# A change to a kernel

A Trainium2 kernel in raw Bass. Each change is traced through the code before it is run; then its result is given, and at the end why.

## The inputs

From the reference program:

~~~python
D_MODEL = 1024
BATCH = 1
SEQ = 1024
DEPTH = 1
DEC_BATCH = 1
DEC_SEQ = 64
PAST_LEN = 2048
CHUNK = 64
NH_A = 4
D_A = 1024
DH_A = D_A // NH_A
D_B = 1024
CONV_W = 31
D_FF = 2816
FFN_CONV_W = 3
EPS = 1e-6
SPLITS = [D_A, 2 * D_A, 3 * D_A, 4 * D_A, 4 * D_A + NH_A, 4 * D_A + 2 * NH_A, 4 * D_A + 2 * NH_A + 2 * D_B]
N_IN = 4 * D_A + 2 * NH_A + 2 * D_B + 2 * D_MODEL
kernel_name = 'mlstm_conformer_hybrid_stream'
_drawn_inputs = setup_inputs
def setup_inputs(seed: int = 0) -> dict:
    key = jax.random.key(seed)
    ks = jax.random.split(key, 32)
    nrm = jax.random.normal
    f32 = jnp.float32
    def gain(k, shape):
        return 1.0 + 0.05 * nrm(k, shape, f32)
    return {
        'x_prompt': nrm(ks[0], (BATCH, SEQ, D_MODEL), f32),
        'x_sample': nrm(ks[1], (DEC_BATCH, DEC_SEQ, D_MODEL), f32),
        'state_mlstm_C': 0.05 * nrm(ks[2], (DEPTH, DEC_BATCH, NH_A, DH_A, DH_A), f32),
        'state_mlstm_n': 0.1 * nrm(ks[3], (DEPTH, DEC_BATCH, NH_A, DH_A), f32),
        'state_mlstm_m': jax.random.uniform(ks[4], (DEPTH, DEC_BATCH, NH_A), f32, 0.0, 2.0),
        'cache_conv': 0.5 * nrm(ks[5], (DEPTH, DEC_BATCH, CONV_W - 1, D_B), f32),
        'cache_ffn_conv': nrm(ks[6], (DEPTH, DEC_BATCH, FFN_CONV_W - 1, 2 * D_FF), f32),
        'norm_mix_pre': gain(ks[7], (DEPTH, D_MODEL)),
        'norm_mix_post': gain(ks[8], (DEPTH, D_MODEL)),
        'norm_ffn_pre': gain(ks[9], (DEPTH, D_MODEL)),
        'norm_ffn_post': gain(ks[10], (DEPTH, D_MODEL)),
        'w_in': nrm(ks[11], (DEPTH, D_MODEL, N_IN), f32) * D_MODEL ** -0.5,
        'b_i': 0.1 * nrm(ks[12], (DEPTH, NH_A), f32),
        'b_f': jnp.linspace(3.0, 6.0, NH_A, dtype=f32)[None, :] + 0.1 * nrm(ks[13], (DEPTH, NH_A), f32),
        'mlstm_norm': gain(ks[14], (DEPTH, D_A)),
        'w_proj_a': nrm(ks[15], (DEPTH, D_A, D_MODEL), f32) * D_A ** -0.5,
        'conv_dw': nrm(ks[16], (DEPTH, CONV_W, D_B), f32) * CONV_W ** -0.5,
        'conv_b': 0.02 * nrm(ks[17], (DEPTH, D_B), f32),
        'conv_ln_g': gain(ks[18], (DEPTH, D_B)),
        'conv_ln_b': 0.02 * nrm(ks[19], (DEPTH, D_B), f32),
        'w_proj_b': nrm(ks[20], (DEPTH, D_B, D_MODEL), f32) * D_B ** -0.5,
        'b_proj_b': 0.02 * nrm(ks[21], (DEPTH, D_MODEL), f32),
        'b_merge': 0.1 * nrm(ks[22], (DEPTH, 2 * D_MODEL), f32),
        'w_out': nrm(ks[23], (DEPTH, D_MODEL, D_MODEL), f32) * D_MODEL ** -0.5,
        'w_up': nrm(ks[24], (DEPTH, D_MODEL, 2 * D_FF), f32) * D_MODEL ** -0.5,
        'ffn_dw': nrm(ks[25], (DEPTH, FFN_CONV_W, 2 * D_FF), f32) * FFN_CONV_W ** -0.5,
        'ffn_dw_b': 0.02 * nrm(ks[26], (DEPTH, 2 * D_FF), f32),
        'w_down': nrm(ks[27], (DEPTH, D_FF, D_MODEL), f32) * D_FF ** -0.5,
    }
def setup_inputs(seed=0):
    import zlib
    import numpy as np
    out = dict(_drawn_inputs(seed))
    spreads = {}
    factors = {'conv_ln_b': 4.615, 'ffn_dw_b': 3.501}
    for name, (base, spread) in spreads.items():
        noise = np.random.default_rng([zlib.crc32(name.encode()), seed]).standard_normal(out[name].shape)
        drawn = base * np.exp(spread * noise) if base else spread * noise
        out[name] = __import__('jax').numpy.asarray(drawn.astype(out[name].dtype))
    for name, factor in factors.items():
        out[name] = (out[name] * factor).astype(out[name].dtype)
    return out
~~~

## The kernel

This version passes the check below. Parts that the changes do not touch are left out, as marked.

~~~python
from contextlib import ExitStack
import concourse.bass as bass
from concourse import mybir
F32 = mybir.dt.float32
F32R = mybir.dt.float32r
ALU = mybir.AluOpType
ACT = mybir.ActivationFunctionType
P = 128
D = 1024
KB = D // P
SEQ, DEC = 1024, 64
S0 = SEQ
T = S0 + DEC
# ... lines 14 to 42 left out
def cut(c, at=0):
# ... lines 44 to 87 left out
def wslot(n):
    return n % 3 if n < N_A else (n + 2) % 3
def ring_free(n):
    on_ring = [prod for prod in POS if aslot(NB - 1, prod) in ((2 * wslot(n) + 2) % 6, (2 * wslot(n) + 3) % 6)]
# ... lines 92 to 108 left out
    for r, at in enumerate(WSLOTS):
# ... lines 110 to 122 left out
def cols_of(s):
    t, c = SLOTS[s]
    return xcut(c) if t in START else cut(c)
def width(s):
    return cols_of(s).stop - cols_of(s).start
# ... lines 128 to 136 left out
def step_at(s, after):
    if s not in NTH_FULL:
        return None
    return STEP_IN.get(NTH_FULL[s] - after)
# ... lines 141 to 188 left out
C_HI = (12, 14, 0, 2, 4, 6, 8, 10)
# ... lines 190 to 192 left out
N_WO = 3
# ... lines 194 to 202 left out
def pcut(p, at=0):
# ... lines 204 to 232 left out
DH_W = FB // 2 * P
# ... lines 234 to 236 left out
N_G = 30
# ... lines 238 to 249 left out
def build(nc, x, wts, wdn, par, gate_par, c_in, conv_halo, ffn_halo, y_out, c_out, m_out,
# ... lines 251 to 280 left out
    rx = Room(at_rx)("rx", [P, 2 * KB, T], F32R)
# ... lines 282 to 285 left out
    fraw, flo, fhi = [], [], []
    for s in range(3):
        flo.append(Room(room.at)(f"flo{s}", [P, 1024], F32R))
        fraw.append(room(f"fraw{s}", [P, 1024]))
        fhi.append(room(f"fhi{s}", [P, 1024], F32R))
# ... lines 291 to 301 left out
    room.at = max(room.at, at_dead + 8 * XP[0][1])
# ... lines 303 to 416 left out
    for at in (at_rz, at_rz + 8 * blk, at_s, at_s + 4 * blk, at_rz + 4 * blk, at_rz + 12 * blk):
# ... lines 418 to 424 left out
    with ExitStack() as ctx:
# ... lines 426 to 459 left out
        g4_t = sem("g4_t")
        gt_set = sem("gt_set")
# ... lines 462 to 476 left out
        kv_copied = sem("kv_copied")
# ... lines 478 to 558 left out
        def _(sp):
            def weights(n):
                at = n if n < N_RING else n + KB - N_WO
                sp.dma_start(fraw[wslot(n)][:, :], wts[at]).then_inc(w_in[n % 3], 16)
            def load_x(c):
                for h in range(2):
                    rows = slice(KB + 4 * h, KB + 4 * h + 4)
                    sp.dma_start(fx[:, rows, xcut(c)], x[:, 4 * h:4 * h + 4, xcut(c)]).then_inc(x_in[2 * c + h if c < 2 else c + 2], 16)
# ... lines 567 to 635 left out
            def load_head(h):
                if h == 1:
                    sp.wait_ge(gt_set, 5)
# ... lines 639 to 644 left out
            def pairs():
                for i, (kind, k) in enumerate(PAIRS_B):
# ... lines 647 to 667 left out
                    else:
# ... lines 669 to 672 left out
                        sp.dma_start(rx[:, 0:4, HALF:T].bitcast(F32), scr_b12[0]).then_inc(const_in, 16)
                        sp.dma_start(rx[:, KB:KB + 4, HALF:T].bitcast(F32), scr_b12[1]).then_inc(const_in, 16)
# ... lines 675 to 697 left out
            for s, ((kind, k), c) in enumerate(SLOTS):
                i = step_at(s, 1)
                if i is not None and i + 2 < len(STEPS):
# ... lines 701 to 711 left out
                if s == 3 * XN:
                    sp.wait_ge(const_in, 32)
                    sp.wait_ge(x_lo, 2 * XN)
                    sp.dma_start(scr_b12[0], rx[:, 0:4, HALF:T].bitcast(F32)).then_inc(const_in, 16)
                    sp.dma_start(scr_b12[1], rx[:, KB:KB + 4, HALF:T].bitcast(F32)).then_inc(const_in, 16)
# ... lines 717 to 754 left out
                i = step_at(s, 2)
                if i is not None and STEPS[i][1] == NCHUNK - 1:
                    sp.wait_ge(cupd, 2 * i + 2)
                    sp.dma_start(c_out[0][:, STEPS[i][0]], cb[0][:, :, :]).then_inc(cp_out, 16)
                i = step_at(s, 4)
                if i is not None:
# ... lines 761 to 765 left out
                i = step_at(s, 2)
# ... lines 767 to 770 left out
                if i is not None and STEPS[i][1] == NSTEP - 1 and STEPS[i][0] < 2:
                    load_head(STEPS[i][0] + 2)
                i = step_at(s, 1)
                if i is not None:
# ... lines 775 to 854 left out
            def down_weights(n, h):
                cols = slice(h * DH_W, (h + 1) * DH_W)
                sp.dma_start(draw[n % 2][:, cols], wdn[n % KB][:, cols]).then_inc((a_in, w_in)[h][n % 2], 16)
# ... lines 858 to 926 left out
        def _(pool):
            pool.memset(ones[:, :], 1.0).then_inc(const_set, 1)
            pool.memset(csum[:, :], 0.0).then_inc(const_set, 1)
            pool.memset(eps[:, 0:1], EPS).then_inc(const_set, 1)
            pool.memset(eps[:, 1:2], -0.5).then_inc(const_set, 1)
            pool.memset(ident[:, :], 0.0).then_inc(const_set, 1)
            pool.memset(mask[:, :], 0.0).then_inc(const_set, 1)
            for s in range(2):
                pool.memset(glub[s][:, 0:HALO], 0.0).then_inc(const_set, 1)
            pool.memset(drow[:, :], 0.0).then_inc(const_set, 1)
            pool.wait_ge(const_set, 9)
            pool.affine_select(out=ident[:, :], in_=ident[:, :], compare_op=ALU.not_equal, fill=1.0,
                               base=0, pattern=[[-1, P]], channel_multiplier=1).then_inc(const_set, 1)
            pool.affine_select(out=mask[:, :], in_=mask[:, :], compare_op=ALU.is_ge, fill=-1e30,
                               base=0, pattern=[[1, L]], channel_multiplier=-1).then_inc(const_set, 1)
            def a_rest(i, prod):
                s = aslot(i, prod)
                t, half = {2: (0, 1), 4: (1, 1)}[prod]
                pool.wait_ge(w_hi, a_at(i, -prod))
                pool.dma_start(alo[s][:, :], wts[W_B + 2 * i + t][:, 512 * half:512 * half + 512], accum_op=ALU.add)\
                    .then_inc(a_acc[prod], 16)
            def first_sum(i):
                pool.wait_ge(a_s1, 16 * (i + 1))
                pool.dma_start(araw[aslot(i, 5)][:, :], wts[W_B + 2 * i + 1][:, 512:1024], accum_op=ALU.add).then_inc(a_s1_sum, 16)
            def add_sum(j):
                pool.wait_ge(c_sto[j % 2], 32 * (j // 2 + 1))
                if j == 1:
                    pool.wait_ge(csum_set, 1)
                else:
                    pool.wait_ge(csum_in, 32 * (j - 1))
                pool.dma_start(csum[:, 0:SEQ], scr_c[j][:, 0:SEQ], accum_op=ALU.add).then_inc(csum_in, 16)
                pool.dma_start(csum[:, AS0:AW], scr_c[j][:, SEQ:T], accum_op=ALU.add).then_inc(csum_in, 16)
            for i in range(NB):
                first_sum(i)
                a_rest(i, 2), a_rest(i, 4)
                for j in range(1, KB - 1):
                    if STORE_PAIR.get(j) == i - 1:
                        add_sum(j)
            pool.wait_ge(grp_done, b_at(NB - 1, 3, 1))
            pool.memset(g4[:, :], 0.0).then_inc(const_set, 1)
            pool.memset(row3[0:NH, :], 1.0).then_inc(const_set, 1)
            for s in range(2):
                pool.memset(vt[s][:, DH:VW], 1.0).then_inc(const_set, 1)
            pool.wait_ge(const_set, 15)
            pool.memset(row3[0:NH, 0:SEQ:L], 0.0).then_inc(const_set, 1)
            pool.memset(row3[0:NH, S0:S0 + 1], 0.0).then_inc(const_set, 1)
            def whole(n):
                pool.dma_start(fhi[wslot(n)][:, :], wts[n]).then_inc(w_cast, 16)
            def rest(n):
                pool.wait_ge(w_hi, hi_of(n))
                pool.dma_start(flo[wslot(n)][:, :], wts[n], accum_op=ALU.add).then_inc(w_acc[n % 2], 16)
            tile = 0
            for s in range(NS):
                i = step_at(s, 1)
                if i is not None:
                    p = i % 2
                    pool.wait_ge(dsm, 2 * i + 2)
                    pool.tensor_tensor(sm[p][:, 2:3], sm[p][:, 1:2], eps[:, 1:2], ALU.pow).then_inc(rs_set, 1)
                for j, at in STORE_SLOT.items():
                    if s == at + 2 and j < KB - 1:
                        add_sum(j)
                if s == S_B + 1:
                    for j in range(1, KB - 1):
                        if STORE_PAIR.get(j) == NB - 1:
                            add_sum(j)
                if is_last(s) and SLOTS[s][0][0] not in ("mu", "var"):
                    tile += 1
                    if N_BY_DVE <= tile + 1 < N_IN:
                        rest(tile + 1)
                    if N_BY_DVE <= tile + 2 < N_IN:
                        pool.wait_ge(grp_done, done(s))
                        whole(tile + 2)
            pool.wait_ge(grp_done, N_UP)
            pool.wait_ge(x1_out[0], 32)
            pool.wait_ge(hn32, 3 * KB)
            for u in (ub0[0], ub0[1], ub1):
# ... lines 1003 to 1009 stand in the diff
                        pe.wait_ge(*rows(k))
# ... lines 1011 to 1018 stand in the diff
                for h in range(2):
                    pe.wait_ge(x_hi, h + 1)
                    for k in range(4 * h, 4 * h + 4):
                        w = slice(k * P, (k + 1) * P)
                        pe.matmul(b, hi[:, w], rx[:, k, xcut(0)], start=(k == 0), stop=False)
                        pe.matmul(b, lo[:, w], rx[:, k, xcut(0)], start=False, stop=False)
                for h in range(2):
                    pe.wait_ge(x_lo, h + 1)
                    for k in range(4 * h, 4 * h + 4):
                        w = slice(k * P, (k + 1) * P)
                        mm = pe.matmul(b, hi[:, w], rx[:, KB + k, xcut(0)], start=False, stop=(k == KB - 1))
                mm.then_inc(grp_done, 1)
            pe.wait_ge(const_set, 2)
            def sum_x(c):
                if c < 2:
                    for k in range(KB):
                        if (c, k) == (0, 4):
                            pe.wait_ge(xsq_dve, 1)
                        elif k % 4 == 0:
                            pe.wait_ge(xsq_set, 2 * c + k // 4 if c else 1)
                        mm = pe.matmul(bank(2 + c, 0, XW), ones[:, :], xsq[c][:, k, :], start=(k == 0), stop=(k == KB - 1))
                else:
                    pe.wait_ge(xsum, 2 * c - 2)
                    pe.matmul(bank(2 + c, 0, XW), ones[:, :], xsq[c % 2][:, 0, :], start=True, stop=False)
                    mm = pe.matmul(bank(2 + c, 0, XW), ones[:, :], xsq[c % 2][:, 1, :], start=False, stop=True)
                mm.then_inc(x_ms, 1)
            def warm(times):
                for _ in range(times):
                    pe.matmul(bank(7), ones[:, :], csum[:, 0:512], start=True, stop=True)
            def gate_turn():
                pe.wait_ge(c12_set, 2 * NB)
                pe.wait_ge(c11_set, 2 * NB)
                pe.wait_ge(c21_set, 2 * NB)
                pe.wait_ge(const_set, 17)
                pe.wait_ge(gate_act, 6)
                pe.wait_ge(gate_dve, 14)
                for j in range(NSTEP):
                    mm = pe.transpose(bank(5, 0, 1536)[:, j * P:(j + 1) * P], g4[:, step_cols(j)], ident[:, :])
                mm.then_inc(g4_t, 1)
            def scores(i):
# ... lines 1059 to 1066 stand in the diff
                elif j == 0:
                    pe.wait_ge(qk_in, 64 + 96 * h)
                if i:
                    pe.wait_ge(kv_copied, 2 * i)
                    pe.wait_ge(a_set, i)
                for b in range(4):
                    mm = pe.transpose(bank(2, b * P, P), q[:, b, cols], ident[:, :])
                mm.then_inc(kv_full, 1)
                for b in range(2):
                    mm = pe.matmul(bank(3, 0, L), q[:, b, cols], q[:, 4 + b, cols], start=(b == 0), stop=(b == 1))
                mm.then_inc(s_full, 1)
            def values(i):
                h, j = STEPS[i]
                p = i % 2
                cols = step_cols(j)
                c = cb[j // NCHUNK]
                pe.wait_ge(a_set, i + 1)
                pe.wait_ge(kv_copied, 2 * i + 2)
                if i:
                    pe.wait_ge(hn_set, i)
                    pe.wait_ge(cupd, 2 * i)
                if j == NCHUNK:
                    pe.wait_ge(cb_in, 16 * (h + 1))
                if j:
                    for b in range(2):
                        pe.matmul(bank(5, 0, VW), qkv[h % 2][:, 4 + b, cols], c[:, b, :], start=(b == 0), stop=(b == 1))
                pe.matmul(bank(4, 0, VW), wt[p][:, :], vt[p][:, :], start=True, stop=True).then_inc(nq_full, 1)
                for b in range(2):
                    mm = pe.matmul(bank(6 + b, 0, VW), kw[p][:, b * P:(b + 1) * P], vt[p][:, :], start=True, stop=True)
                mm.then_inc(n_full, 1)
            warm(3)
            sum_x(0)
            warm(2)
            sum_x(1)
            def part_b(prod, u):
                x, y = pcut(2 * u), pcut(2 * u + 1)
                if prod == 1:
                    return rx[:, 0:4, x], rx[:, 8:12, x]
                if prod == 2:
                    return rx[:, 4:8, x], rx[:, 12:16, x]
                if prod == 5:
                    return rx[:, 0:4, y], rx[:, 8:12, y]
                if prod == 3:
                    return rx[:, 4:8, y], rx[:, 12:16, y]
                if prod == 6:
                    return frn[:, 0:4, y], frn[:, 0:4, x]
                if prod == 4:
                    return frn[:, 4:8, y], frn[:, 4:8, x]
                return n3hi[u][:, :, :], n3lo[u][:, :, :]
            def pairs():
                pe.wait_ge(x_log, XN)
                for i in range(NB):
                    for prod, u in order_b(i):
                        w = XP[2 * u][1]
                        e = 2 * i + u + 1
                        if prod in (1, 6, 7, 4):
                            b = bank(2 * (i % 2) + u, 0, w)
                            if prod == 6:
                                pe.wait_ge(p1_set, e)
                            elif prod == 7:
                                pe.wait_ge(u2_set, e)
                            elif prod == 4:
                                pe.wait_ge(u3_set, e)
                            elif i == 0:
                                pe.wait_ge(t_free, EVAC_AT[S_B - 2 + u])
                            elif i >= 2:
                                pe.wait_ge(c21_set, e - 4)
                        elif prod == 2:
                            b = bank(6 + u, 0, w)
                            if i:
                                pe.wait_ge(c11_set, e - 2)
                        else:
                            b = bank(4 + u, 0, w)
                            if prod == 3:
                                pe.wait_ge(c22_set, e)
                            elif i:
                                pe.wait_ge(c12_set, e - 2)
                        if prod in a_acc:
                            pe.wait_ge(a_acc[prod], 16 * (i + 1))
                        else:
                            pe.wait_ge(w_lo, N_A + len(LO_ORDER) * i + LO_ORDER.index(prod) + 1)
                        if i == 0 and prod in (5, 6, 7, 4):
                            pe.wait_ge(x_lo, {7: 9, 4: 10}[prod] + 2 * u if prod in (7, 4) else {5: 13, 6: 15}[prod] + u)
                        s = aslot(i, prod)
                        bhi, blo = part_b(prod, u)
                        fresh = prod in (1, 5, 2)
                        for k in range(4):
                            c = slice(k * P, (k + 1) * P)
                            pe.matmul(b, ahi[s][:, c], bhi[:, k, :], start=(fresh and k == 0), stop=False, skip_group_check=True)
                            pe.matmul(b, ahi[s][:, c], blo[:, k, :], start=False, stop=False, skip_group_check=True)
                            mm = pe.matmul(b, alo[s][:, c], bhi[:, k, :], start=False, stop=(k == 3), skip_group_check=True)
                        mm.then_inc(grp_done, 1)
            tile = {}
            for s, ((kind, k), c) in enumerate(SLOTS):
                if s == S_B:
                    pairs()
                    pe.wait_ge(const_in, 96)
                if s == S_B + 1:
                    pe.wait_ge(c21_set, 2 * NB)
                if s >= 2 and s not in (S_B, S_B + 1):
                    pe.wait_ge(t_free, EVAC_AT[s - 2])
                if s == S_B:
                    pe.wait_ge(c21_set, 2 * NB - 1)
                b = bank(s % 2, 0, width(s))
                if kind == "mu" or kind == "var":
                    if kind == "mu":
                        pe.wait_ge(csum_set, 3)
                    else:
                        pe.wait_ge(csq_set, KB + 2)
                    src = csum if kind == "mu" else csq
                    if c == 2:
                        pe.matmul(b[:, 0:SEQ - 2 * CH], ones[:, :], src[:, 2 * CH:SEQ], start=True, stop=True)
                        pe.matmul(b[:, SEQ - 2 * CH:T - 2 * CH], ones[:, :], src[:, AS0:AW], start=True, stop=True)\
                            .then_inc(grp_done, 1)
                    else:
                        pe.matmul(b, ones[:, :], src[:, cut(c)], start=True, stop=True).then_inc(grp_done, 1)
                else:
                    n = tile.setdefault((kind, k), len(tile))
                    assert kind != "gate" or n == N_GATE
                    if c == 0:
                        if n < N_BY_DVE:
# ... lines 1188 to 1195 stand in the diff
                        first_product(b)
                    elif kind == "gate":
                        for j in range(KB):
                            w = slice(j * P, (j + 1) * P)
                            pe.matmul(b, fhi[wslot(n)][:, w], rx[:, j, cols_of(s)], start=(j == 0), stop=False)
# ... lines 1201 to 1207 stand in the diff
                        sum_x(3)
                if s == GATE_END + 8:
                    gate_turn()
# ... lines 1211 to 1216 stand in the diff
            for n in range(KB):
                pe.wait_ge(w_lo, OPS + PB0 + n + 1 - LO0)
                for c in range(NC):
                    i = 3 * n + c
                    if i >= 6:
                        pe.wait_ge(mb_set, i - 5)
                    if i == 1:
                        pe.wait_ge(t_free, EVAC_AT[NS - 1])
                    rows = (lambda k: (c_lo, k + 1)) if n == 0 and c == 0 else None
                    product(bank(i % 6, 0, wd(c)), fhi[wslot(PB0 + n)], flo[wslot(PB0 + n)], rows, rz, cut(c),
                            his=C_HI, los=[k + 1 for k in C_HI])
            for n in range(KB):
                pe.wait_ge(w_lo, OPS + PA0 + n + 1 - LO0)
                for c in range(NC):
                    i = 3 * n + c
                    if i >= 6:
                        pe.wait_ge(mix_step, i - 5)
                    else:
                        pe.wait_ge(mb_set, 3 * KB - 5 + i)
                    rows = (lambda k: (zlo, k + 1)) if n == 0 and c == 0 else None
                    product(bank(i % 6, 0, wd(c)), fhi[wslot(PA0 + n)], flo[wslot(PA0 + n)], rows, rx, cut(c))
            def sum_o(p):
                pe.wait_ge(oss_set, (11, 16, 24, 32)[p])
                if p:
                    pe.wait_ge(o_log, 2 * p - 1)
                pe.matmul(bank(6, 0, pw(p)), ones[:, :], oss[p % 2][:, 0:pw(p)], start=True, stop=True).then_inc(o_ms, 1)
            def sum_x1(p):
                pe.wait_ge(x1sum, 2 * p + 2)
                if p:
                    pe.wait_ge(o_log, 2 * p)
                pe.matmul(bank(7, 0, pw(p)), ones[:, :], fa[:, 0, pcut(p)], start=True, stop=False)
                pe.matmul(bank(7, 0, pw(p)), ones[:, :], fa[:, 1, pcut(p)], start=False, stop=True).then_inc(o_ms, 1)
            seen = set()
            for i, (m, p) in enumerate(WO_ORDER):
                if i < 6:
                    pe.wait_ge(mix_step, 3 * KB - 5 + i)
                else:
                    pe.wait_ge(o_set, i - 5)
                if m < N_WO:
                    hi, lo = fhi[wslot(WO0 + m)], flo[wslot(WO0 + m)]
                    if m not in seen:
                        pe.wait_ge(w_lo, OPS + WO0 + m + 1 - LO0)
                else:
                    hi, lo = xhi[m - N_WO], xlo[m - N_WO]
                    if m not in seen:
                        pe.wait_ge(wx_lo, m - N_WO + 1)
                seen.add(m)
                rows = (lambda k: (mixlo, 3 * k + 1)) if i == 0 else None
                if p and WO_ORDER[i - 1][1] == 0:
                    pe.wait_ge(mixlo, 3 * KB)
                product(bank(i % 6, 0, pw(p)), hi, lo, rows, rz, pcut(p))
                if i in (11, 16, 25):
                    sum_o({11: 0, 16: 1, 25: 2}[i])
                if i in (15, 21, 30):
                    sum_x1({15: 0, 21: 1, 30: 2}[i])
            for q, (j, t, p) in enumerate(PLAIN):
                if q < 6:
                    pe.wait_ge(o_set, 27 + q)
                else:
                    pe.wait_ge(plain_set, PLAIN_EVAC[q - 6])
                pe.wait_ge(w_lo, lo_of(j, 1) - LO0)
                if (j, t) == (0, 0):
                    pe.wait_ge(hn_lo, 2 * p + 2)
                at = 1024 * t
                product(bank((len(WO_ORDER) + q) % 6, 0, pw(p)), uhi[j][:, at:at + 1024], ulo[j][:, at:at + 1024], None, rz, pcut(p))
                if q == 0:
                    sum_o(3)
                if q == 3:
                    sum_x1(3)
            def part(prod, u):
                x = slice(XP[2 * u][0], XP[2 * u][0] + XP[2 * u][1])
                y = slice(XP[2 * u + 1][0], XP[2 * u + 1][0] + XP[2 * u + 1][1])
                if prod == 1:
                    return rz[:, 0:4, x], rz[:, 8:12, x]
# ... lines 1291 to 1353 left out
                if c == 2:
                    pe.wait_ge(osq_set, N_WO_OUT + 3 * KB)
                    mm = pe.matmul(bank(6, 0, w), ones[:, :], dsq[(3 * KB - 1) % 2][:, 0:w], start=False, stop=True)
                mm.then_inc(o_ms, 1)
            def down(n, k, b):
                c, m = divmod(n, KB)
                w, g = DCOL[c][1], FB * c + k
                kk = slice(k * P, (k + 1) * P)
                pe.matmul(b, dhi[n % 2][:, kk], ghi[g % N_G][:, 0:w], start=(k == 0), stop=False, skip_group_check=True)
                pe.matmul(b, dhi[n % 2][:, kk], glo[g % N_G][:, 0:w], start=False, stop=False, skip_group_check=True)
                mm = pe.matmul(b, dlo[n % 2][:, kk], ghi[g % N_G][:, 0:w], start=False, stop=(k == FB - 1), skip_group_check=True)
                if k in (FB // 2 - 1, FB - 1):
                    mm.then_inc(grp_done, 1)
                elif m == KB - 1:
                    mm.then_inc(g_free, 1)
            for n in range(3 * KB):
                c, m = divmod(n, KB)
                w = DCOL[c][1]
                b = bank(n % 6, 0, w)
                if n < 6:
                    if n in (0, 1):
                        pe.wait_ge(c21_set, 2 * NB + 2 * (FB - 2 - N_PLAIN) + n + 1)
                    elif n in (2, 3):
                        pe.wait_ge(c21_set, 2 * NB + 2 * (FB - N_PLAIN) + n - 3)
                    else:
                        pe.wait_ge(c12_set, given(FB - 1, n - 4))
                else:
                    pe.wait_ge(o_set, N_WO_OUT + n - 5)
                for k in range(FB - 1 if n == 0 else FB):
                    if n == 1 and k == LAST_AFTER:
                        pe.wait_ge(gl, FB)
                        down(0, FB - 1, bank(0, 0, w))
                    if k % (FB // 2) == 0:
                        pe.wait_ge(w_lo, N_WLO + 2 * n + k // (FB // 2) + 1 - LO0)
                    if m == 0:
                        pe.wait_ge(gl, FB * c + k + 1)
                    down(n, k, b)
                if n in (8, 16):
                    sum_d(n // 8 - 1)
            sum_d(2)
        @block.scalar
        def _(act):
            def whole(n):
                act.wait_ge(w_in[n % 3], W_IN[n])
                act.activation(fhi[wslot(n)][:, :], fraw[wslot(n)][:, :], ACT.Copy).then_inc(w_hi, 1)
            def minus(n):
                act.wait_ge(w_cast, 16 * NB + 16 * (n + 1 - N_BY_DVE))
                act.activation(flo[wslot(n)][:, :], fhi[wslot(n)][:, :].bitcast(F32), ACT.Copy, scale=-1.0).then_inc(w_hi, 1)
            act.preload_act_table_set("natural_log_exp_and_others")
            def x_squares(c, h):
                if c < 2:
                    act.wait_ge(x_in[2 * c + h], 16)
                else:
                    act.wait_ge(x_in[c + 2], 32)
                if c >= 2:
                    act.wait_ge(x_ms, c - 1)
                act.activation(xsq[c % 2][:, 4 * h:4 * h + 4, :], fx[:, KB + 4 * h:KB + 4 * h + 4, xcut(c)], ACT.Square)\
                    .then_inc(xsq_set, 1)
            def x_root(c):
                act.wait_ge(x_ms, c + 1)
                act.activation(rst[c][:, :], bank(2 + c, 0, XW), ACT.Ln, bias=eps[:, 0:1], scale=1.0 / D).then_inc(x_log, 1)
                act.wait_ge(x_log, c + 1)
                act.activation(rst[c][:, :], rst[c][:, :], ACT.Exp, scale=-0.5).then_inc(x_r, 1)
            def x_whole(c, h):
                act.wait_ge(x32, KB * c + 4 * h + 4)
                act.activation(rx[:, 4 * h:4 * h + 4, xcut(c)], fn[:, 4 * h:4 * h + 4, xcut(c)], ACT.Copy).then_inc(x_hi, 1)
            x_squares(0, 0)
            whole(0)
            act.wait_ge(const_set, 11)
            x_root(0)
            x_squares(1, 0), x_squares(1, 1)
            x_whole(0, 0), x_whole(0, 1)
            whole(1), whole(2)
            x_root(1)
            x_squares(2, 0), x_squares(2, 1)
# ... lines 1429 to 1434 stand in the diff
                act.activation(vt[p][:, 0:DH], bank(2, DH, DH), ACT.Copy).then_inc(kv_copied, 1)
                act.activation(kw[p][:, :], bank(2, 0, DH), ACT.Copy, scale=gt[:, 16 * j + 12 + h:16 * j + 13 + h])\
                    .then_inc(kv_copied, 1)
                act.wait_ge(w_neg, i + 1)
                act.activation(wt[p][:, :], wt[p][:, :], ACT.Exp).then_inc(w_exp, 1)
            def values(i):
                h, j = STEPS[i]
                p = i % 2
                if j:
                    act.wait_ge(nq_full, i + 1)
                    if i >= 2:
                        act.wait_ge(zt_set, i - 1)
                    act.activation(hn[p][:, :], bank(5, 0, VW), ACT.Copy, scale=gt[:, 16 * j + 4 + h:16 * j + 5 + h])\
                        .then_inc(t1_set, 1)
                act.wait_ge(hn_set, i + 1)
                if i >= 2:
                    act.wait_ge(zs_set, i - 1)
                act.activation(zt[p][:, :], hn[p][:, 0:DH], ACT.Square, accum_out=sm[p][:, 3:4]).then_inc(ssq, 1)
            def normed(i):
                p = i % 2
                act.wait_ge(rs_set, i + 1)
                act.wait_ge(ssq, i + 1)
                act.activation(zt[p][:, :], hn[p][:, 0:DH], ACT.Copy, scale=sm[p][:, 2:3]).then_inc(zt_set, 1)
            def evac(s, kind, k, c):
                b = bank(s % 2, 0, width(s))
                act.wait_ge(grp_done, done(s))
                here = cols_of(s)
                if kind == "ua":
                    g = glub[k % 2]
                    n1 = min(here.stop, SEQ) - here.start
                    act.activation(g[:, HALO + here.start:HALO + here.start + n1], b[:, 0:n1], ACT.Copy, scale=0.5)\
                        .then_inc(t_free, 1)
                    if is_last(s):
                        act.activation(g[:, GS0:GW], b[:, n1:n1 + DEC], ACT.Copy, scale=0.5).then_inc(t_free, 1)
                elif kind == "ub":
                    if c == 0 and k:
                        act.wait_ge(glu_set, 2 * k)
                    if (kind, k) not in START:
                        act.activation(spl[0][:, here], b, ACT.Tanh, scale=0.5).then_inc(t_free, 1)
                    else:
                        act.activation(spl[0][:, here], b, ACT.Copy).then_inc(t_free, 1)
                elif kind == "gate":
                    if c == 0:
                        act.wait_ge(const_set, 17)
                    act.activation(r_i[0:NH, cut(c)], b[0:NH, :], ACT.Identity, bias=gpar[:, 0:1]).then_inc(t_free, 1)
                    act.activation(r_f[0:NH, cut(c)], b[32:32 + NH, :], ACT.Identity, bias=gpar[:, 1:2])\
                        .then_inc(t_free, 1)
                    act.activation(r_t[0:NH, cut(c)], b[64:64 + NH, :], ACT.Copy).then_inc(t_free, 1)
                    act.activation(g4[0:NH, cut(c)], b[96:96 + NH, :], ACT.Copy).then_inc(t_free, 1)
                elif kind in ("q", "k", "v"):
                    h = k // 2
                    at = 2 * "kvq".index(kind) + k % 2
                    act.activation(qkv[h % 2][:, at, cut(c)], b, ACT.Copy, scale=DH ** -0.5 if kind == "k" else 1.0)\
                        .then_inc(t_free, 1)
                elif kind in ("ga", "gb", "o"):
                    i = TANH_OUT.index((kind, k))
                    if c == 0:
                        if i:
                            act.wait_ge(spl_out[i % 2], 16 * (i // 2 + V0_STORES[i % 2][NB] - 1 + i % 2))
                        if i == 0:
                            act.wait_ge(glu_set, 4)
                    bias = 0.0
                    if kind != "o":
                        at = PHALF["b" + kind] + k
                        bias = halfs[:, at:at + 1]
                    act.activation(spl[i % 2][:, cut(c)], b, ACT.Tanh, bias=bias, scale=0.5).then_inc(t_free, 1)
                    if kind == "gb" and c == NC - 1:
                        act.wait_ge(t_free, EVAC_AT[s])
                        act.activation(spl[i % 2][:, :], spl[i % 2][:, :], ACT.Copy, bias=0.5, scale=0.5).then_inc(spl_set, 1)
                    if kind == "o" and c == NC - 1:
                        act.wait_ge(t_free, EVAC_AT[s])
                        act.activation(spl[i % 2][:, :], spl[i % 2][:, :], ACT.Identity, bias=mnq[:, k:k + 1], scale=mnq[:, k:k + 1])\
                            .then_inc(spl_set, 1)
                elif kind == "mu":
# ... lines 1509 to 1524 left out
            def part_whole(u, which):
# ... lines 1526 to 1533 left out
                elif which == 1:
                    act.wait_ge(grp_done, done(S_B - 1))
                    act.wait_ge(const_in, 64)
                    act.activation(rx[:, 0:4, y], fn[:, 0:4, y], ACT.Copy).then_inc(x_hi, 1)
# ... lines 1538 to 1617 left out
            for s, ((kind, k), c) in enumerate(SLOTS):
# ... lines 1619 to 1630 left out
                i = step_at(s, 0)
                if i is not None:
                    scores(i)
# ... lines 1634 to 1689 left out
                i = step_at(s, 2)
                if i is not None:
                    normed(i)
                i = step_at(s, 1)
                if i is not None:
                    values(i)
                j = PASS2.get(s)
                if j is not None:
                    hi = C_HI[j]
                    act.wait_ge(nt_set, 3 * j + 3)
                    act.activation(fz[:, hi, :], fz[:, hi + 1, :], ACT.Tanh).then_inc(nth, 1)
                j = PASS2.get(s - 1)
                if j is not None:
                    act.wait_ge(nc32, j + 1)
                    act.activation(rz[:, C_HI[j], :], fz[:, C_HI[j] + 1, :], ACT.Copy).then_inc(c_hi, 1)
            for n in range(KB):
                act.wait_ge(grp_done, G_PB + 3 * (n + 1))
                whole(PB0 + n + 2)
                if n < KB - 1:
                    act.wait_ge(zo_set, n + 1)
                    act.activation(rx[:, n, :], fx[:, KB + n, :], ACT.Copy).then_inc(zhi, 1)
                if n == KB - 2:
                    act.wait_ge(zo_set, KB)
                    act.activation(rx[:, KB - 1, :], fx[:, 2 * KB - 1, :], ACT.Copy).then_inc(zhi, 1)
# ... lines 1714 to 1784 left out
            def into(u, p, src, done):
                if p < 3:
                    act.activation(u[:, pcut(p, 2)], src, ACT.Copy).then_inc(done, 1)
                else:
                    n = SEQ - XP[3][0]
                    act.activation(u[:, 2 + XP[3][0]:2 + SEQ], src[:, 0:n], ACT.Copy).then_inc(done, 1)
                    act.activation(u[:, SEQ + 4:UBW], src[:, n:n + DEC], ACT.Copy).then_inc(done, 1)
# ... lines 1792 to 1882 left out
            def down_hi(n, h):
                cols = slice(h * DH_W, (h + 1) * DH_W)
                act.wait_ge((a_in, w_in)[h][n % 2], W_DOWN[h][n % 2] + 16 * (n // 2 + 1))
                act.activation(dhi[n % 2][:, cols], draw[n % 2][:, cols], ACT.Copy).then_inc(w_hi, 1)
# ... lines 1887 to 1985 left out
        def _(dve):
            def rest(n):
                dve.wait_ge(w_hi, hi_of(n))
                if n == N_GATE:
                    lo, raw, hi = (t[wslot(n)][:, :].rearrange("p (k c) -> p k c", c=P)[:, :, P // 2:P] for t in (fhi, fraw, fhi))
                    dve.tensor_tensor(lo, raw, hi.bitcast(F32), ALU.subtract).then_inc(w_lo, 1)
                    return
                dve.tensor_tensor(flo[wslot(n)][:, :], fraw[wslot(n)][:, :], fhi[wslot(n)][:, :].bitcast(F32), ALU.subtract)\
# ... lines 1994 to 2005 left out
            def x_rest(c):
                for h in range(2):
                    dve.wait_ge(x_hi, 2 * c + h + 1)
                    rows = slice(KB + 4 * h, KB + 4 * h + 4)
                    dve.tensor_tensor(rx[:, rows, xcut(c)], fn[:, 4 * h:4 * h + 4, xcut(c)],
                                      rx[:, 4 * h:4 * h + 4, xcut(c)].bitcast(F32), ALU.subtract).then_inc(x_lo, 1)
# ... lines 2012 to 2069 left out
            def gate_columns():
                dve.wait_ge(g4_t, 1)
                cols9 = ps[:, 5 * 512:5 * 512 + NSTEP * P].rearrange("p (c t q) -> p c t q", t=4, q=32)
                dve.tensor_copy(gt[:, :].rearrange("p (c t h) -> p c t h", t=4, h=NH), cols9[:, :, :, 0:NH])\
                    .then_inc(gt_set, 1)
                dve.wait_ge(gt_set, 1)
                at = 16 * NCHUNK
                dve.memset(gt[0:L - DEC, at:at + NH], -1e30).then_inc(gt_set, 1)
                dve.memset(gt[0:L - DEC, at + 12:at + 16], 0.0).then_inc(gt_set, 1)
                floor = gt[:, :].rearrange("p (c t h) -> p c t h", t=4, h=NH)[:, :, 2, :]
                dve.tensor_scalar(floor, floor, 1e18, None, ALU.min).then_inc(gt_set, 1)
                dve.wait_ge(gt_set, 4)
                dve.tensor_tensor(floor, floor, floor, ALU.mult).then_inc(gt_set, 1)
# ... lines 2083 to 2097 left out
            def scores(i):
                p = i % 2
                dve.wait_ge(w_exp, i + 1)
                dve.wait_ge(s_full, i + 1)
                dve.tensor_tensor(wt[p][:, :], bank(3, 0, L), wt[p][:, :], ALU.mult).then_inc(a_set, 1)
# ... lines 2103 to 2147 left out
            def conv_op(k, n):
# ... lines 2149 to 2163 left out
                elif kind != "c":
                    acc, src, w, tapw = {
# ... lines 2166 to 2168 left out
                    if i:
                        dve.wait_ge(tap, done + CONV_ORDER[k].index((kind, i - 1)) + 1)
                        dve.scalar_tensor_tensor(acc, src[:, i:i + w], tapw, acc, ALU.mult, ALU.add).then_inc(tap, 1)
                    else:
# ... lines 2173 to 2177 left out
                        dve.tensor_scalar(acc, src[:, i:i + w], tapw, None, ALU.mult).then_inc(tap, 1)
# ... lines 2179 to 2222 left out
            def c_rest(j):
                if j is not None:
# ... lines 2225 to 2262 left out
            def part_rest(u, which):
# ... lines 2264 to 2273 left out
                elif which == 1:
                    dve.tensor_tensor(rx[:, 8:12, y], fn[:, 0:4, y], rx[:, 0:4, y].bitcast(F32), ALU.subtract).then_inc(x_lo, 1)
# ... lines 2276 to 2325 left out
            for s, ((kind, k), c) in enumerate(SLOTS):
# ... lines 2327 to 2354 left out
                i = step_at(s, 3)
                if i is not None:
                    rows_out(i)
                i = step_at(s, 0)
                if i is not None:
                    exponents(i)
                    scores(i)
# ... lines 2362 to 2380 left out
                if j is not None:
# ... lines 2382 to 2392 left out
                if j is not None:
                    dve.wait_ge(nth, j + 1)
                    hi = C_HI[j]
                    dve.scalar_tensor_tensor(fz[:, hi + 1, :], fz[:, hi, :], 1.0, fz[:, hi + 1, :], ALU.add, ALU.mult)\
                        .then_inc(nc32, 1)
                c_rest(PASS2.get(s - 2))
                i = step_at(s, 1)
                if i is not None:
# ... lines 2401 to 2406 left out
            def gated_head_lo(n):
                dve.wait_ge(zhi, n + 1)
                dve.tensor_tensor(rx[:, KB + n, :], fx[:, KB + n, :], rx[:, n, :].bitcast(F32), ALU.subtract)\
# ... lines 2410 to 2480 left out
            def up_lo(j, turn):
                s = j % 2
                dve.wait_ge(w_hi, OPS_HI - OPS + lo_of(j, turn))
                if j < N_PLAIN:
                    lo, raw, hi = ulo[s][:, :], uraw[s][:, :], uhi[s][:, :]
                elif turn == 2:
                    lo, raw, hi = slo[s][:, :], sraw[s][:, :], shi[s][:, :]
                else:
                    at = slice(512 * (turn - 1), 512 * (turn - 1) + 1024)
                    lo, raw, hi = ulo[s][:, at], uraw[s][:, at], uhi[s][:, at]
                    dve.wait_ge(asum, 3 * NB + 4 * (j - N_PLAIN) + 4)
                dve.tensor_tensor(lo, raw, hi.bitcast(F32), ALU.subtract).then_inc(w_lo, 1)
# ... lines 2493 to 2584 left out
            def onto(u, p, src, done):
                if p < 3:
                    dve.tensor_tensor(u[:, pcut(p, 2)], u[:, pcut(p, 2)], src, ALU.add).then_inc(done, 1)
                else:
                    n = SEQ - XP[3][0]
                    f = u[:, 2 + XP[3][0]:2 + SEQ]
                    dve.tensor_tensor(f, f, src[:, 0:n], ALU.add).then_inc(done, 1)
                    f = u[:, SEQ + 4:UBW]
                    dve.tensor_tensor(f, f, src[:, n:n + DEC], ALU.add).then_inc(done, 1)
# ... lines 2594 to 2605 left out
            def down_lo(n, h):
                cols = slice(h * DH_W, (h + 1) * DH_W)
                dve.wait_ge(w_hi, OPS_HI - OPS + N_WLO + 2 * n + h + 1)
                dve.tensor_tensor(dlo[n % 2][:, cols], draw[n % 2][:, cols], dhi[n % 2][:, cols].bitcast(F32), ALU.subtract)\
                    .then_inc(w_lo, 1)
            def gated_lo(b):
                w = DCOL[b // FB][1]
                dve.wait_ge(gh, b + 1)
                src = cva if b == FB - 1 else graw[b % N_G]
                dve.tensor_tensor(glo[b % N_G][:, 0:w], src[:, 0:w], ghi[b % N_G][:, 0:w].bitcast(F32), ALU.subtract).then_inc(gl, 1)
# ... lines 2616 to 2702 left out
def kernel(**inputs):
# ... lines 2704 to 2716 left out
    at = 4 * D
# ... lines 2718 to 2739 left out
    def cols(a):
        return a.reshape(-1, P).T
    par = np.zeros((P, NPAR), np.float32)
    for name, a in (("pre", g["norm_mix_pre"]), ("post", g["norm_mix_post"]), ("fpre", g["norm_ffn_pre"]),
# ... lines 2744 to 2746 left out
        par[:, PV[name]:PV[name] + KB] = cols(a)
# ... lines 2748 to 2780 left out
~~~

## The check

Each version is built for the chip and then run in the instruction-level simulator with its race detector on. The run must end, and the outputs must be finite and agree with the reference within bounds. A version can fail by a data race, a semaphore race, a deadlock, NaN or inf, wrong values, a read of memory that it has not written, or a refusal by the build. The simulator fills memory that was never written with NaN and refuses most reads of bytes that still belong to an earlier tile.

## Change 1, to the kernel above

~~~diff
--- before.py
+++ after.py
@@ -1003,7 +1003,7 @@
                 pool.memset(u[:, 0:2], 0.0).then_inc(const_set, 1)
         @block.tensor
         def _(pe):
-            def product(b, hi, lo, rows, src, cols, at=0, halfway=None, his=range(KB), los=range(KB, 2 * KB)):
+            def product(b, hi, lo, rows, src, cols, his=range(KB), los=range(KB, 2 * KB)):
                 for k in range(KB):
                     w = slice(k * P, (k + 1) * P)
                     if rows is not None:
@@ -1011,8 +1011,6 @@
                     pe.matmul(b, hi[:, w], src[:, his[k], cols], start=(k == 0), stop=False)
                     pe.matmul(b, hi[:, w], src[:, los[k], cols], start=False, stop=False)
                     mm = pe.matmul(b, lo[:, w], src[:, his[k], cols], start=False, stop=(k == KB - 1))
-                    if halfway is not None and k == at:
-                        halfway()
                 mm.then_inc(grp_done, 1)
             def first_product(b):
                 hi, lo = fhi[0], flo[0]
@@ -1059,8 +1057,6 @@
                 h, j = STEPS[i]
                 q = qkv[h % 2]
                 cols = step_cols(j)
-                if i == 0:
-                    pe.wait_ge(gt_set, 5)
                 if j == 0 and h == 0:
                     pe.wait_ge(t_free, EVAC_AT[last_slot("q", 2 * h + 1)])
                     pe.wait_ge(qk_in, 64)
@@ -1188,8 +1184,7 @@
                             pe.wait_ge(w_lo, rest_of(n))
                         else:
                             pe.wait_ge(w_acc[n % 2], 16 * NB + ACC_IN[n])
-                    i = step_at(s, 0)
-                    rows, halfway = None, (lambda: scores(i)) if i is not None else None
+                    rows = None
                     if (kind, k) == START[0]:
                         rows = lambda j: (x_lo, 2 * c + 1 + j // 4)
                     if s == 0:
@@ -1201,7 +1196,7 @@
                             mm = pe.matmul(b, fhi[wslot(n)][:, w], rx[:, KB + j, cols_of(s)], start=False, stop=(j == KB - 1))
                         mm.then_inc(grp_done, 1)
                     else:
-                        product(b, fhi[wslot(n)], flo[wslot(n)], rows, rx, cols_of(s), 3, halfway)
+                        product(b, fhi[wslot(n)], flo[wslot(n)], rows, rx, cols_of(s))
                     if s == 3:
                         sum_x(2)
                     if s == 4:
@@ -1211,6 +1206,9 @@
                 i = step_at(s, 1)
                 if i is not None:
                     values(i)
+                i = step_at(s, -1)
+                if i is not None:
+                    scores(i)
             pe.wait_ge(t_free, EVAC_AT[NS - 2])
             pe.wait_ge(a_set, len(STEPS))
             pe.wait_ge(hn_set, len(STEPS))
@@ -1429,6 +1427,8 @@
             def scores(i):
                 h, j = STEPS[i]
                 p = i % 2
+                if i == 0:
+                    act.wait_ge(gt_set, 5)
                 act.wait_ge(kv_full, i + 1)
                 if i >= 2:
                     act.wait_ge(n_full, i - 1)
~~~

### Trace

1. The hunks, in order.
 - (a) `product` loses `at` and `halfway`. `his` and `los` move up in its signature.
 - (b) The call `halfway()` after the matmuls of `k == at` goes.
 - (c) PE `scores(0)` loses `pe.wait_ge(gt_set, 5)`.
 - (d) The slot loop no longer builds a `halfway` from `step_at(s, 0)`.
 - (e) The slot-loop call drops `3, halfway`.
 - (f) `scores(i)` on PE is issued at the end of a slot, after `values`, for `step_at(s, -1)`. It touches banks 2 and 3, `kv_full` and `s_full`.
 - (g) ACT `scores(0)` gains `act.wait_ge(gt_set, 5)`.

2. Signature. Printed callers of `product` pass six or seven positionals, ending in `cols` (for example `rx, cut(c)`), and give `his=C_HI, los=...` by keyword. None passes a seventh positional for `at` after the edit. Lines 1291 to 1353 are left out and could hold another call; nothing printed suggests one using `halfway`. `mm.then_inc(grp_done, 1)` still follows each product once, so the `done(s)` counts hold.

3. Where `scores(i)` lands. `step_at(s, after)` returns `STEP_IN.get(NTH_FULL[s] - after)`. If step i sits at full slot n, then `after=0` matched n, and `after=-1` matches n-1, since (n-1)+1 = n. So scores(i) moves from after k=3 of slot n to the end of slot n-1: four k-groups and one slot-start earlier. Each step is issued once provided a full slot n-1 exists. Step 0 follows the q tiles and the gate, since it waits on their evacuation, so earlier product slots exist. The definition of `NTH_FULL` is left out.

4. Order against `values`. With steps in consecutive full slots, the old order was scores(i) in n, values(i-1) at the end of n, scores(i+1) in n+1, values(i) at the end of n+1. The new order is scores(i) at the end of n-1; then values(i-1) followed by scores(i+1) at the end of n; then values(i) at the end of n+1. With a step every second slot, scores(i) at n-1 is followed by values(i) then scores(i+1), both at the end of n+1. The sequence of these PE instructions is the same in both cases, because the new lines stand after `values(i)`.

5. Can the earlier scores(i) block for ever? It waits for `kv_copied >= 2*i` and `a_set >= i`.
 - Take i = 1 with consecutive slots. PE stands at the end of n0 and needs kv_copied 2 and a_set 1.
 - ACT gives the two copies in its slot n0 iteration from kv_full 1, issued at the end of n0-1. It then gives `w_exp`. DVE multiplies after w_exp 1 and s_full 1.
 - Before, scores(1) stood inside the product of slot n0+1, where that product had not yet raised `grp_done`. The finished PE increments were those through the end of slot n0. They are the same now, as product n0 and its values come first. No producer sees fewer PE signals than before when full slots are adjacent.
 - If a "mu" or "var" slot lies between, only that slot's `grp_done` would be missing, and the step i-1 work of ACT and DVE belongs to an earlier iteration.
 - The last step, i = 35 if four heads of nine steps, needs kv_copied 70 and a_set 35, both of step 34. The cycle does not form in the printed lines.

6. The first step and heads. scores(0) waits `t_free` at `EVAC_AT[last_slot("q", 1)]` and `qk_in` 64. Could that q slot now come after scores(0)? The old wait sat in the middle of slot n0, so that slot was at most the one before. Its product is issued before the new place, unless it is a slot that `NTH_FULL` skips, which an ordinary product slot such as q is not expected to be. For head 1 the threshold is 64+96 = 160. `load_head(1)` on SP has its own `sp.wait_ge(gt_set, 5)`, fed by DVE. Head 2 is loaded two slots after head 0's last step, about nine steps ahead of need.

7. The dropped PE wait: who still protects `gt`? ACT reads `gt[:, 16*j+12+h...]` in the kw copy. It formerly inherited DVE's order through PE. Now `act.wait_ge(gt_set, 5)` precedes it directly. DVE's increments are the tensor_copy, two memsets, the min and the multiply: five in all, so 5 means every one finished. Later reads on ACT follow in its queue, after the wait.

8. PSUM after the dropped wait. `gate_turn` transposes into `bank(5, 0, 1536)`, which is banks 5, 6 and 7, and DVE reads them in `gate_columns`. scores(0) writes banks 2 and 3 only, so no bank is shared. values(0) writes banks 4, 6 and 7: does it overtake DVE's read? It first does `pe.wait_ge(kv_copied, 2)`. Both kv_copied increments come from ACT after its gt_set wait, so DVE's read is finished on that path. Bank 5 is first written by values(1), later still. The Trainium skill says two engines on one bank and quadrant collide, and this chain keeps them apart.

9. Is gate_turn still issued in time? ACT now holds at gt_set 5, which needs g4_t. The old PE wait in the middle of slot n0 forced gate_turn to an earlier slot, and its line stands above the new scores call within a slot. Even if scores(0) came first, PE no longer waits for gt_set there and would go on to gate_turn. ACT formerly stood at kv_full 1, which also could not arrive before gt_set 5. So ACT blocks no more of its later work than before.

10. Banks 2 and 3 earlier in time. Their prior users are `sum_x(0)`, `sum_x(1)` and the odd-i products of `pairs`. The readers are closed by `x_log` XN and by `pe.wait_ge(c21_set, 2 * NB)` at slot S_B+1, before any step. For i > 0, kv_copied 2i frees bank 2 and a_set i frees bank 3. Accumulation groups in the product's bank (0 or 1) are no longer interleaved with these. The operands `q[:, b, cols]` are covered by the t_free and qk_in waits, which are unchanged. An SBUF overwrite of `qkv` comes only after later signals, so an earlier read is safer.

11. Buffers written by ACT after kv_full (`vt`, `kw`) sit behind the new gt_set wait. `vt[p]` and `kw[p]` for i >= 2 still wait `n_full` i-1. s_full(1) can now reach DVE before gt_set 5, but DVE is itself the gt_set producer and also needs w_exp, which ACT gives after its wait.

12. Forecast. The riskiest new access is values(0) writing banks 6 and 7 without PE's own gt_set wait, closed by kv_copied 2 behind `act.wait_ge(gt_set, 5)`. What remains open is a slot that `NTH_FULL` may skip just before the first step. The printed lines show no failure, so the version is expected to pass.

Verdict before the run: it passes the check (chance of passing: 87 in 100).

### Result

The version passed the check. It also gave the right result on a Trainium2 chip.

## Why change 1 passed

A near version failed with a data race:

~~~text
RaceCondition: Single-core race (core 0)
READ(gt_70) without proper synchronization with prior op WRITE(gt_70) which is DVE instruction #775, but this READ is only synchronized with DVE instructions through #769.
Prior Instruction I-22082 : DVE TensorCopy wait:S[g4_t]>=1 out=[dt.float32@gt_70_set:[[144, 128], [1, 144]]] in=[dt.float32@ps_set+2560:[[4096, 128], [32, 36], [1, 4]]]  update:S[gt_set]++1
Current Instruction I-17785 : ACT Activation out=[dt.float32@kw0_135_set:[[256, 128], [1, 256]]] in=[dt.float32@ps_set+1024:[[4096, 128], [1, 256]], 0, dt.float32@gt_70_set+12:[[144, 128], [1, 1]], 0] func=ActivationFunctionType.Copy  update:S[kv_copied]++1
~~~

From that version to this one:

~~~diff
--- before.py
+++ after.py
@@ -1428,4 +1428,6 @@
                 h, j = STEPS[i]
                 p = i % 2
+                if i == 0:
+                    act.wait_ge(gt_set, 5)
                 act.wait_ge(kv_full, i + 1)
                 if i >= 2:
~~~

In the kernel before the change, PE's `pe.wait_ge(gt_set, 5)` stood ahead of the transposes that raise `kv_full`. ACT's `act.wait_ge(kv_full, i + 1)` therefore carried DVE's `gt` writes to ACT as well. The change deletes that PE wait and issues `scores(i)` earlier, so `kv_full` alone says nothing about `gt`.

ACT needs `gt` in its second copy of step 0: `scale=gt[:, 16 * j + 12 + h:...]`, column 12 for j = 0, h = 0. `act.wait_ge(gt_set, 5)` now stands ahead of it. DVE's printed sequence raises `gt_set` five times: the copy, two memsets, the minimum and the multiply. The value 5 needs all of them.

The near version differs only in lacking that wait. Its message names DVE's TensorCopy into `gt_70`, waiting on `g4_t`, and the ACT Copy into `kw0` with scale `gt_70_set+12`. ACT was ordered only through DVE #769, before write #775. That is the pair which the added line orders.

The same wait helps PSUM. `values(0)` on PE waits `kv_copied` 2, which ACT raises only after it, so banks 6 and 7 are rewritten after DVE has read the gate transposes. The rule comes from the code and the message: a removed wait may have ordered a reader on another engine.

The trace in hindsight. The forecast was right. Step 7 decided it: it asked who protects `gt` once the PE wait goes, counted the five increments and closed on `act.wait_ge(gt_set, 5)`. Step 8 closed banks 6 and 7 through `kv_copied`.

Step 2 is false in "pass six or seven positionals": after the edit each printed call passes six, `b, hi, lo, rows, src, cols`.

The result settles the doubt in steps 6 and 12 about a skipped slot before the first step, and the possible hidden `product` call in step 2. Steps 3, 5 and 6 rested on the left-out definitions of `NTH_FULL` and `STEP_IN`. The near message confirms the pair of step 7.

To carry over. When a change removes a wait on one engine, list the readers on other engines that were ordered only through that engine's later increments, and check that each has its own wait ahead of its first read.
